# A change to a kernel

A Trainium2 kernel in Tile. Each change is traced through the code before it is run; then its result is given, and at the end why.

## The inputs

From the reference program:

~~~python
D_MODEL = 1024
BATCH = 1
SEQ = 256
DEPTH = 2
N_MIXERS = 2
ATTN_HEADS = 16
ATTN_HEAD_DIM = D_MODEL // ATTN_HEADS
ROT_DIM = ATTN_HEAD_DIM // 4
ROPE_THETA = 500000.0
MOBA_BLOCK = 256
MOBA_TOPK = 3
Q_CHUNK = 64
MLSTM_HEADS = 8
MLSTM_QK_DIM = D_MODEL // (2 * MLSTM_HEADS)
MLSTM_V_DIM = D_MODEL // MLSTM_HEADS
MLSTM_CHUNK = 64
GATE_SOFTCAP = 15.0
MLSTM_IN_WIDTH = 2 * MLSTM_HEADS * MLSTM_QK_DIM + MLSTM_HEADS * MLSTM_V_DIM + D_MODEL + 2 * MLSTM_HEADS
D_FF = ((8 * D_MODEL + 3 * 256 - 1) // (3 * 256)) * 256
RMS_EPS = 1e-6
kernel_name = "hybrid_moba_mlstm_swiglu"
_drawn_inputs = setup_inputs
def setup_inputs(seed: int = 0) -> dict:
    key = jax.random.key(seed)
    ks = jax.random.split(key, 16)
    n_attn = (DEPTH + 1) // 2
    n_mlstm = DEPTH // 2
    out_scale = (2 * DEPTH) ** -0.5
    def dense(k, shape, fan_in, scale=1.0):
        return jax.random.normal(k, shape, jnp.float32) * (scale * fan_in ** -0.5)
    def gain(k, shape):
        return 1.0 + 0.02 * jax.random.normal(k, shape, jnp.float32)
    x = jax.random.normal(ks[0], (BATCH, SEQ, D_MODEL), jnp.float32)
    attn_norm = gain(ks[1], (n_attn, D_MODEL))
    attn_w_qkv = dense(ks[2], (n_attn, D_MODEL, 3 * D_MODEL), D_MODEL)
    attn_w_o = dense(ks[3], (n_attn, D_MODEL, D_MODEL), D_MODEL, out_scale)
    mlstm_norm = gain(ks[4], (n_mlstm, D_MODEL))
    mlstm_w_in = dense(ks[5], (n_mlstm, D_MODEL, MLSTM_IN_WIDTH), D_MODEL)
    i_bias = 0.1 * jax.random.normal(ks[6], (n_mlstm, MLSTM_HEADS), jnp.float32)
    f_bias = (jnp.linspace(3.0, 6.0, MLSTM_HEADS, dtype=jnp.float32)[None, :]
              + 0.1 * jax.random.normal(ks[7], (n_mlstm, MLSTM_HEADS), jnp.float32))
    mlstm_b_gates = jnp.concatenate([i_bias, f_bias], axis=-1)
    mlstm_head_norm = gain(ks[8], (n_mlstm, D_MODEL))
    mlstm_w_out = dense(ks[9], (n_mlstm, D_MODEL, D_MODEL), D_MODEL, out_scale)
    ffn_norm = gain(ks[10], (DEPTH, D_MODEL))
    ffn_w_gate_up = dense(ks[11], (DEPTH, D_MODEL, 2 * D_FF), D_MODEL)
    ffn_w_down = dense(ks[12], (DEPTH, D_FF, D_MODEL), D_FF, out_scale)
    final_norm = gain(ks[13], (D_MODEL,))
    return {"x": x, "attn_norm": attn_norm, "attn_w_qkv": attn_w_qkv, "attn_w_o": attn_w_o,
            "mlstm_norm": mlstm_norm, "mlstm_w_in": mlstm_w_in, "mlstm_b_gates": mlstm_b_gates,
            "mlstm_head_norm": mlstm_head_norm, "mlstm_w_out": mlstm_w_out,
            "ffn_norm": ffn_norm, "ffn_w_gate_up": ffn_w_gate_up, "ffn_w_down": ffn_w_down,
            "final_norm": final_norm}
def setup_inputs(seed=0):
    import zlib
    import numpy as np
    out = dict(_drawn_inputs(seed))
    spreads = {}
    factors = {'attn_norm': 8.0,
     'mlstm_norm': 4.339,
     'mlstm_head_norm': 8.0,
     'ffn_norm': 4.773,
     'final_norm': 2.739}
    for name, (base, spread) in spreads.items():
        noise = np.random.default_rng([zlib.crc32(name.encode()), seed]).standard_normal(out[name].shape)
        drawn = base * np.exp(spread * noise) if base else spread * noise
        out[name] = __import__('jax').numpy.asarray(drawn.astype(out[name].dtype))
    for name, factor in factors.items():
        out[name] = (out[name] * factor).astype(out[name].dtype)
    return out
~~~

## The kernel

This version passes the check below. Parts that the changes do not touch are left out, as marked.

~~~python
from contextlib import ExitStack
import concourse.bass as bass
import concourse.tile as tile
from concourse import mybir
from concourse._compat import with_exitstack
F32 = mybir.dt.float32
F32R = mybir.dt.float32r
BF16 = mybir.dt.bfloat16
AF = mybir.ActivationFunctionType
ALU = mybir.AluOpType
PSUM = bass.MemoryType.PSUM
P = 128
S = 256
NF = 8
# ... lines 15 to 23 stand in the diff
def unit_names():
# ... lines 25 to 31 stand in the diff
        for j in range(4, NJ):
            while nd <= j - LAG and j >= 6:
                n.append((f"d{l}", nd // 2, nd % 2))
# ... lines 35 to 43 stand in the diff
    nc = tc.nc
    names = unit_names()
    index = {n: i for i, n in enumerate(names)}
    const = ctx.enter_context(tc.tile_pool(name="const", bufs=1))
    raw_pool = ctx.enter_context(tc.tile_pool(name="raw", bufs=RAW))
    w_pool = ctx.enter_context(tc.tile_pool(name="wsplit", bufs=8))
    xp = ctx.enter_context(tc.tile_pool(name="xp", bufs=1))
    sm = ctx.enter_context(tc.tile_pool(name="small", bufs=2))
    ps_pool = ctx.enter_context(tc.tile_pool(name="ps", bufs=4, space=PSUM))
    acc_pool = ctx.enter_context(tc.tile_pool(name="acc", bufs=4, space=PSUM))
    ctx.enter_context(tc.manual_schedule(engines={mybir.EngineType.PE}))
    def ps_tile():
        return ps_pool.tile([P, 512], F32, name="ps", tag="ps")
    def acc_tile():
        return acc_pool.tile([P, 512], F32, name="acc", tag="acc")
    warm = const.tile([P, S], BF16, name="warm")
    nc.gpsimd.memset(warm, 0.0)
    wps = acc_tile()
    for _ in range(WARM):
        nc.tensor.matmul(wps[:, 0:S], lhsT=warm[:, 0:P], rhs=warm, start=True, stop=True)
    dummy = const.tile([P, 1], F32, name="dummy")
# ... lines 65 to 101 stand in the diff
        prefetch(c + 1 + look)
        return split[c]
    tcos = tab_t[:, C_COS:C_COS + S]
    tsin = tab_t[:, C_SIN:C_SIN + S]
    amask = tab_t[:, C_AMASK:C_AMASK + S]
    ident = tab_t[:, C_ID:C_ID + P]
    meancol = const.tile([P, 1], F32, name="meancol")
# ... lines 109 to 111 left out
    def mm(o, lhsT, rhs, start, stop):
        nc.tensor.matmul(o, lhsT=lhsT, rhs=rhs, start=start, stop=stop, skip_group_check=True)
    def mm3(o, a, b, start, stop):
        mm(o, a[0], b[0], start, False)
        mm(o, a[0], b[1], False, False)
        mm(o, a[1], b[0], False, stop)
    class Norm:
        def __init__(self, col):
            self.col = col
# ... lines 121 to 126 stand in the diff
            nc.vector.scalar_tensor_tensor(out=self.l[:, f], in0=X[:, f], scalar=wc,
                                           in1=self.h[:, f].bitcast(F32), op0=ALU.mult, op1=ALU.subtract)
        def square(self, f):
            if self.ssum is None:
                self.ssum = sm.tile([P, S], F32, name="ssum", tag="ssum", bufs=1)
                nc.gpsimd.tensor_mul(self.ssum, X[:, f], X[:, f])
            else:
                sq = sm.tile([P, S], F32, name="sq", tag="sq")
                nc.gpsimd.tensor_mul(sq, X[:, f], X[:, f])
                nc.gpsimd.tensor_add(self.ssum, self.ssum, sq)
        def mean(self):
            ms = acc_tile()
            for t in range(2):
                mm(ms[:, t:t + 1], self.ssum[:, t * P:(t + 1) * P], meancol, True, True)
            self.r = sm.tile([P, 2], F32, name="r", tag="r")
            nc.vector.tensor_scalar(self.r, ms[:, 0:2], EPS, None, op0=ALU.add)
            nc.gpsimd.tensor_tensor(out=self.r, in0=self.r, in1=mhalf, op=ALU.pow)
        def rows(self):
            pb = acc_tile()
            for t in range(2):
                nc.tensor.transpose(pb[:, t * P:(t + 1) * P], self.r[:, t:t + 1].to_broadcast([P, P]), ident)
            self.R = sm.tile([P, S], F32, name="R", tag="R")
            nc.scalar.copy(self.R, pb[:, 0:S])
        def R2(self):
            return self.R.unsqueeze(1).to_broadcast([P, 2, S])
        def x(self, f):
# ... lines 153 to 212 stand in the diff
    fin = {}
    def final_part(b):
        xs = X[:, 2 * b:2 * b + 2].rearrange("p f t -> p (f t)")
        if b in (0, 3):
            fin[b] = sm.tile([P, 512], F32, name="fss", tag=f"fss{b}", bufs=1)
            nc.scalar.activation(fin[b], xs, AF.Square)
        else:
            sq = sm.tile([P, 512], F32, name="fsq", tag="fsq", bufs=1)
# ... lines 221 to 224 left out
        ms = ps_tile()
# ... lines 226 to 233 left out
        pb = ps_tile()
        for t in range(2):
            nc.tensor.transpose(pb[:, t * P:(t + 1) * P], r[:, t:t + 1].to_broadcast([P, P]), ident)
        for f in range(NF):
            nc.vector.scalar_tensor_tensor(out=X[:, f], in0=X[:, f], scalar=vt[:, V_FINAL + f:V_FINAL + f + 1],
                                           in1=pb[:, 0:S], op0=ALU.mult, op1=ALU.mult)
            if f % 2:
# ... lines 241 to 254 stand in the diff
        nc.vector.tensor_sub(u[:, 512:1024], mv, u[:, 0:512].bitcast(F32))
        st = pool.tile([P, 2, 768], F32R, name="stk", tag="stk", bufs=bufs)
        for hh in range(2):
            r = slice(hh * 64, hh * 64 + 64)
            nc.sync.dma_start(out=st[0:64, hh].bitcast(F32), in_=u[r, 0:768].bitcast(F32))
            nc.sync.dma_start(out=st[64:128, hh, 0:512].bitcast(F32), in_=u[r, 512:1024].bitcast(F32))
            nc.sync.dma_start(out=st[64:128, hh, 512:768].bitcast(F32), in_=u[r, 0:256].bitcast(F32))
        return st
    def dots(o, T, a0, na, m0, nm):
        a = T[:, 256 + a0:256 + a0 + na]
        mm(o, a, T[:, m0:m0 + nm], True, False)
        mm(o, a, T[:, 512 + m0:512 + m0 + nm], False, True)
    with ExitStack() as actx:
        ap = actx.enter_context(tc.tile_pool(name="attn", bufs=3))
        ap1 = actx.enter_context(tc.tile_pool(name="attn1", bufs=1))
# ... lines 270 to 273 left out
        VT = ap1.tile([P, 2, 16, P], F32R, name="VT")
        swap = [8 + i if i < 8 else i - 8 if i < 16 else i for i in range(32)]
        st = {}
        def rotary(hp, bank):
            b3 = bank.rearrange("p (g t) -> p g t", g=2)
            qk = ap.tile([P, 512], F32, name="qk", tag="qk", bufs=2)
# ... lines 280 to 286 left out
        def v_evict(n0, banks):
            for t in range(2):
                src = banks[t].rearrange("p (h two d) -> p h two d", two=2, d=64)
                dst = VT[:, t, n0 * 8:n0 * 8 + 8].rearrange("p (h two) d -> p h two d", two=2)
                for o in range(2):
                    hs, ls = slice(o * 64, o * 64 + 64), slice(64 - o * 64, 128 - o * 64)
                    nc.scalar.activation(dst[:, :, o, hs], src[:, :, o], AF.Copy, scale=n.r[:, t:t + 1])
                    nc.vector.scalar_tensor_tensor(out=dst[:, :, o, ls], in0=src[:, :, o], scalar=n.r[:, t:t + 1],
# ... lines 295 to 342 stand in the diff
                nc.scalar.copy(o[r, :], po[q, hh * S:(hh + 1) * S])
                nc.vector.tensor_add(o[r, :], po[r, hh * S:(hh + 1) * S], o[r, :])
            oh = ap.tile([P, S], F32R, name="oh", tag="oh", bufs=2)
            ol = ap.tile([P, S], F32R, name="ol", tag="ol", bufs=2)
# ... lines 347 to 404 stand in the diff
            t = fp.tile([P, 512], F32, name="tgu", tag="tgu", bufs=2)
            nc.vector.tensor_mul(t.rearrange("p (g t) -> p g t", g=2), bank.rearrange("p (g t) -> p g t", g=2),
                                 n.R2())
            s = fp.tile([P, S], F32, name="sil", tag="sil", bufs=2)
            nc.scalar.activation(s, t[:, 0:S], AF.Silu)
            hd = fp.tile([P, S], F32, name="hd", tag="hd", bufs=2)
            nc.vector.tensor_mul(hd, s, t[:, S:512])
            hh = fp.tile([P, S], F32R, name="hh", tag="hh", bufs=7)
            hl = fp.tile([P, S], F32R, name="hl", tag="hl", bufs=7)
            nc.scalar.copy(hh, hd)
            nc.vector.tensor_sub(hl, hd, hh.bitcast(F32))
            hid[j] = (hh, hl)
        banks = first_block(f"gu{l}", n)
        for j in range(4):
            post(j, banks[j])
        acc = []
        def down(j):
            if not acc:
                acc.extend(acc_tile() for _ in range(4))
            out_tiles(acc, unit(f"d{l}", j // 2, j % 2), hid.pop(j), j == 0, False)
        nd = 0
        for j in range(4, NJ):
# ... lines 427 to 439 stand in the diff
        mp = mctx.enter_context(tc.tile_pool(name="ml", bufs=2))
        m1 = mctx.enter_context(tc.tile_pool(name="ml1", bufs=1))
        gw = m1.tile([P, NF, 16], F32, name="gw")
        nc.scalar.dma_start(out=gw, in_=wg)
        gwh = m1.tile([P, NF, 16], F32R, name="gwh")
        gwl = m1.tile([P, NF, 16], F32R, name="gwl")
# ... lines 446 to 458 stand in the diff
        nc.gpsimd.memset(VV[:, :, :, 128:129].bitcast(F32), 1.0)
        nc.gpsimd.memset(VV[:, :, :, 257:258].bitcast(F32), 0.0)
        og = m1.tile([P, 2, 1024], F32, name="og")
        banks = first_block("mqk", n)
        mst = {}
        for hp in range(4):
            qkt = m1.tile([P, 512], F32, name=f"mqk{hp}")
# ... lines 466 to 473 left out
        def v_evict2(i, banks):
            for t in range(2):
                src = banks[t].rearrange("p (h d) -> p h d", d=P)
                vh = VV[:, t, 4 * i:4 * i + 4, 0:P]
                vl = VV[:, t, 4 * i:4 * i + 4, 129:257]
                nc.scalar.activation(vh, src, AF.Copy, scale=n.r[:, t:t + 1])
                nc.vector.scalar_tensor_tensor(out=vl, in0=src, scalar=n.r[:, t:t + 1], in1=vh.bitcast(F32),
                                               op0=ALU.mult, op1=ALU.subtract)
        G = m1.tile([P, 2, 16], F32, name="G")
        logf = m1.tile([P, 2, 8], F32, name="logf")
# ... lines 484 to 490 stand in the diff
                nc.vector.scalar_tensor_tensor(out=G[:, t], in0=tp[:, t * 16:(t + 1) * 16], scalar=n.r[:, t:t + 1],
                                               in1=vt[:, V_BIAS:V_BIAS + 16], op0=ALU.mult, op1=ALU.add)
            nc.scalar.activation(G, G, AF.Tanh, scale=1.0 / 15.0)
            nc.vector.tensor_scalar(G, G, 15.0, None, op0=ALU.mult)
            gf = G[:, :, 8:16]
            e = m1.tile([P, 2, 8], F32, name="ge")
            nc.vector.scalar_tensor_tensor(out=e, in0=gf, scalar=-1.0, in1=gf, op0=ALU.mult, op1=ALU.max)
# ... lines 498 to 506 left out
            nc.vector.tensor_scalar(p, z2, 2.0 / 17.0, None, op0=ALU.mult)
            for c in (15, 13, 11, 9, 7, 5, 3, 1):
                nc.vector.scalar_tensor_tensor(out=p, in0=p, scalar=2.0 / c, in1=z2 if c > 1 else z, op0=ALU.add,
                                               op1=ALU.mult)
            nc.vector.scalar_tensor_tensor(out=logf, in0=gf, scalar=0.0, in1=p, op0=ALU.min, op1=ALU.subtract)
        zrow = m1.tile([8, S], F32, name="zrow")
        nc.gpsimd.memset(zrow, 0.0)
# ... lines 514 to 525 stand in the diff
            rows = m1.tile([8, 512], F32, name="rows", tag="rows")
            nc.scalar.copy(rows, rp[0:8, :])
            nc.vector.tensor_tensor_scan(mrow, rows[:, 0:S], rows[:, S:512], 0.0, ALU.add, ALU.max)
            for t in range(2):
                sl = slice(t * P, (t + 1) * P)
                nc.vector.tensor_tensor_scan(frow[:, sl], rows[:, sl], zrow[:, sl], 0.0, ALU.add, ALU.add)
            nc.vector.tensor_sub(frow, frow, mrow)
            nc.scalar.copy(AR[0:8, P:384], frow)
            nc.scalar.copy(AR[0:8, 0:P], frow[:, P:S])
# ... lines 535 to 546 stand in the diff
            E = mp.tile([P, 384], F32, name="E", tag="E", bufs=2)
            for i, b in enumerate((1, 0, 2)):
                nc.scalar.activation(E[:, i * P:(i + 1) * P], ep[:, i * P:(i + 1) * P], AF.Exp,
# ... lines 550 to 555 stand in the diff
            dots(sp[:, 0:P], T, P, P, P, P)
            nc.vector.scalar_tensor_tensor(out=E, in0=sp[:, 0:384], scalar=0.125, in1=E, op0=ALU.mult, op1=ALU.mult)
            ph = mp.tile([P, 384], F32R, name="mph", tag="mph", bufs=3)
            pl = mp.tile([P, 384], F32R, name="mpl", tag="mpl", bufs=3)
            nc.scalar.copy(ph, E)
# ... lines 561 to 586 stand in the diff
            ym[h] = y
        yt = {}
        def heads_c(h):
            y = ym.pop(h)
# ... lines 591 to 598 stand in the diff
                                           op1=ALU.subtract)
            yt[h] = (yh, yl)
        def o_evict(i, banks):
            rh = sm.tile([P, 2], F32, name="rh", tag="rh")
            nc.vector.tensor_scalar(rh, n.r, 0.5, None, op0=ALU.mult)
            for t in range(2):
# ... lines 605 to 637 stand in the diff
    import numpy as np
    t = np.zeros((P, C_END), np.float32)
    pos = np.arange(S, dtype=np.float32)
    inv = np.float32(500000.0) ** (-np.arange(0, 16, 2, dtype=np.float32) / np.float32(16))
    ang = pos[:, None] * inv.astype(np.float32)[None, :]
    cos, sin = np.cos(ang).T, np.sin(ang).T
# ... lines 644 to 652 left out
    t[:, C_EMASK:C_EMASK + S] = np.tile(np.where(i <= j, 0.0, -30000.0), (1, 2))
# ... lines 654 to 659 left out
def _chunks(d):
# ... lines 661 to 663 left out
    def pair(a, ca, cb, h):
        u = np.stack([cols(a, ca, ca + P), cols(a, cb, cb + P)], axis=2)
        return u[:, 4 * h:4 * h + 4].reshape(P, 1024)
    def wide(a, c0, i, h):
        k = (i % 2) * 4 + h * 2
        return cols(a, c0 + (i // 2) * 512, c0 + (i // 2) * 512 + 512)[:, k:k + 2].reshape(P, 1024)
    def rows(a, i, h):
        return a[(2 * i + h) * P:(2 * i + h + 1) * P]
# ... lines 672 to 694 stand in the diff
    return np.stack(out)
def kernel(**inputs):
    import numpy as np
    import concourse.bacc as bacc
    from concourse.bass_utils import run_bass_kernel_spmd
    d = {k: np.asarray(v) for k, v in inputs.items()}
    def col(v):
# ... lines 702 to 723 left out
~~~

## The check

Each version is built for the chip and then run in the instruction-level simulator with its race detector on. The run must end, and the outputs must be finite and agree with the reference within bounds. A version can fail by a data race, a semaphore race, a deadlock, NaN or inf, wrong values, a read of memory that it has not written, or a refusal by the build. The simulator fills memory that was never written with NaN and refuses most reads of bytes that still belong to an earlier tile. Tile gives a tile its slot at its first write; tiles of one tag take their slots in the order in which the code first writes them, while other ready work may be reordered; a deadlock over slots is found when the kernel is built.

## Change 1, to the kernel above

~~~diff
--- before.py
+++ after.py
@@ -15,9 +15,9 @@
 NJ = 22
 EPS = 1e-6
 LOOK = 4
-RAW = 6
+RAW = 4
 LAG = 5
-WARM = 40
+WARM = 20
 C_COS, C_SIN, C_AMASK, C_ID = 0, 256, 512, 768
 C_EMASK, C_TRIU, C_TRIS, C_ID2, C_END = 896, 1152, 1280, 1408, 1416
 V_ATTN, V_FFN0, V_MLSTM, V_FFN1, V_FINAL, V_HEAD, V_BIAS, V_END = 0, 8, 16, 24, 32, 40, 48, 64
@@ -25,7 +25,7 @@
     def each(name, ids):
         return [(name, i, h) for i in ids for h in range(2)]
     def outer(name):
-        return [(name, i, h) for h in range(2) for i in range(4)]
+        return [(name + "*", k, 0) for k in range(NF)]
     def ffn(l):
         n = outer(f"gu{l}")
         nd = 0
@@ -35,9 +35,10 @@
                 nd += 1
             n += each(f"gu{l}", [j])
         return n + [(f"d{l}", i // 2, i % 2) for i in range(nd, NJ)]
-    n = each("aqk", range(4)) + each("av", range(2)) + each("aqk", range(4, 8)) + each("av", range(2, 4))
+    n = outer("aqk") + each("av", (0, 1)) + each("aqk", (4, 5, 6)) + each("av", (2, 3)) + each("aqk", (7,))
     n += each("ao", range(4)) + ffn(0)
-    n += outer("mqk") + each("mv", range(4)) + each("mo", range(4)) + each("mout", range(4)) + ffn(1)
+    n += outer("mqk") + each("mv", (0, 1)) + each("mo", (0, 1)) + each("mv", (2, 3)) + each("mo", (2, 3))
+    n += each("mout", range(4)) + ffn(1)
     return n
 @with_exitstack
 def trunk_kernel(ctx: ExitStack, tc: tile.TileContext, x, w, wg, vec, tab, out):
@@ -65,37 +66,33 @@
     nc.scalar.activation(dummy, warm[:, 0:1], AF.Exp)
     X = xp.tile([P, NF, S], F32, name="X")
     vt = const.tile([P, V_END], F32, name="vt")
-    tab_t = const.tile([P, C_EMASK], F32, name="tab_t")
+    tab_t = const.tile([P, C_END], F32, name="tab_t")
     raws = []
     split = {}
-    pieces = {0: 4, 1: 2}
     def load(upto):
         while len(raws) < min(upto, len(names)):
             c = len(raws)
             raw = raw_pool.tile([P, 1024], F32, name="raw", tag="raw")
-            step = 1024 // min(pieces.get(c, 1), 2)
-            for o in range(0, 1024, step):
-                nc.sync.dma_start(out=raw[:, o:o + step], in_=w[c][:, o:o + step])
-                if c < 2:
-                    f = (2 * c + o // step) * 2
-                    nc.sync.dma_start(out=X[:, f:f + 2], in_=x[:, f:f + 2])
+            o = 0
+            if c == 0:
+                nc.sync.dma_start(out=raw[:, 0:S], in_=w[c][:, 0:S])
+                o = S
+            if c < NF:
+                nc.sync.dma_start(out=X[:, c], in_=x[:, c])
+            nc.sync.dma_start(out=raw[:, o:], in_=w[c][:, o:])
+            if c == 3:
+                nc.sync.dma_start(out=tab_t, in_=tab)
             raws.append(raw)
     def prefetch(upto):
         for c in range(len(split), min(upto, len(names))):
-            load(c + RAW)
+            load(c + RAW - 1)
             wh = w_pool.tile([P, 1024], F32R, name="wh", tag="wh")
             wl = w_pool.tile([P, 1024], F32R, name="wl", tag="wl")
-            step = 1024 // pieces.get(c, 1)
-            for o in range(0, 1024, step):
-                sl = slice(o, o + step)
+            for sl in (slice(0, S), slice(S, 1024)) if c == 0 else (slice(0, 1024),):
                 nc.scalar.copy(wh[:, sl], raws[c][:, sl])
                 nc.vector.tensor_sub(wl[:, sl], raws[c][:, sl], wh[:, sl].bitcast(F32))
-                if c < 2:
-                    k = 2 * (c * 2 + o // 512)
-                    if o % 512 == 0:
-                        n0.feed(k)
-                    if (o + step) % 512 == 0:
-                        n0.feed(k + 1)
+                if c < NF and sl.start == 0:
+                    n0.feed(c)
             split[c] = (wh, wl)
     def unit(name, i, h, look=LOOK):
         c = index[(name, i, h)]
@@ -121,6 +118,7 @@
             self.h = xp.tile([P, NF, S], F32R, name="xh", tag="xh")
             self.l = xp.tile([P, NF, S], F32R, name="xl", tag="xl")
             self.ssum = None
+            self.order = ExitStack()
         def feed(self, f):
             wc = vt[:, self.col + f:self.col + f + 1]
             nc.scalar.activation(self.h[:, f], X[:, f], AF.Copy, scale=wc)
@@ -153,60 +151,89 @@
             return (self.h[:, f], self.l[:, f])
         def xt(self, f, t):
             return (self.h[:, f, t * P:(t + 1) * P], self.l[:, f, t * P:(t + 1) * P])
-    def pair_block(name, ids, banks, n, wk, look=LOOK):
-        us = {}
-        for k in wk:
-            for i, b in zip(ids, banks):
-                if (i, k // 4) not in us:
-                    us[i, k // 4] = unit(name, i, k // 4, look)
-                u = us[i, k // 4]
+    def pair_block(name, i, n, bank):
+        for k in range(NF):
+            if k % 4 == 0:
+                u = unit(name, i, k // 4)
+            for g in range(2):
+                o = (k % 4) * S + g * P
+                mm3(bank[:, g * S:(g + 1) * S], (u[0][:, o:o + P], u[1][:, o:o + P]), n.x(k),
+                    k == 0 and g == 0, k == NF - 1)
+            yield
+    def first_block(name, n):
+        banks = [ps_tile() for _ in range(4)]
+        for k in range(NF):
+            u = unit(name + "*", k, 0)
+            for i in range(4):
                 for g in range(2):
-                    o = (k % 4) * S + g * P
-                    mm3(b[:, g * S:(g + 1) * S], (u[0][:, o:o + P], u[1][:, o:o + P]), n.x(k),
+                    o = i * S + g * P
+                    mm3(banks[i][:, g * S:(g + 1) * S], (u[0][:, o:o + P], u[1][:, o:o + P]), n.x(k),
                         k == 0 and g == 0, k == NF - 1)
-    def first_block(name, n, nb=4, outer=True):
-        banks = [ps_tile() for _ in range(nb)]
-        if outer:
-            pair_block(name, range(nb), banks, n, range(7))
-            n.mean()
-            pair_block(name, range(nb), banks, n, range(7, 8))
-        else:
-            for i in range(nb):
-                pair_block(name, [i], [banks[i]], n, range(8))
-                if i == 1:
-                    n.mean()
-        n.rows()
+            if k == 0:
+                n.order.close()
+            if k == 5:
+                n.mean()
+            if k == 6:
+                n.rows()
         return banks
-    def tok_block(name, i0, n):
+    def tok_block(name, i0, n, evict):
         banks = [acc_tile() for _ in range(2)]
-        for hf in range(2):
-            for k in range(4):
-                if k % 2 == 0:
-                    u = unit(name, i0 + hf, k // 2)
-                for t in range(2):
-                    wh, wl = (a[:, (k % 2) * 512:(k % 2 + 1) * 512] for a in u)
-                    mm3(banks[t], n.xt(hf * 4 + k, t), (wh, wl), hf == 0 and k == 0, hf == 1 and k == 3)
-            yield banks
+        for k in range(NF):
+            if k % 2 == 0:
+                u = unit(name, i0 + k // 4, k // 2 % 2)
+            for t in range(2):
+                wh, wl = (a[:, (k % 2) * 512:(k % 2 + 1) * 512] for a in u)
+                mm3(banks[t], n.xt(k, t), (wh, wl), k == 0, k == NF - 1)
+                yield
+        evict(i0 // 2, banks)
+    class Stream:
+        def __init__(self, *gens):
+            self.gens = list(gens)
+        def fill(self, steps):
+            while steps > 0 and self.gens:
+                ready, gen = self.gens[0]
+                if not ready():
+                    return
+                self.gens[0] = (always, gen)
+                if next(gen, self) is self:
+                    self.gens.pop(0)
+                else:
+                    steps -= 1
+    def always():
+        return True
     def out_tiles(acc, u, rhs, first, last, fs=range(NF)):
         for f in fs:
             o = f * P
             mm3(acc[f // 2][:, (f % 2) * S:(f % 2 + 1) * S], (u[0][:, o:o + P], u[1][:, o:o + P]), rhs,
                 first and f % 2 == 0, last)
+    def out_steps(acc, name, i, src):
+        for b in range(4):
+            if b == 0:
+                if i == 0:
+                    acc.extend(acc_tile() for _ in range(4))
+                u, rhs = unit(name, i // 2, i % 2), src.pop(i)
+            out_tiles(acc, u, rhs, i == 0, False, fs=(2 * b, 2 * b + 1))
+            yield
     def residual(acc, b):
         xs = X[:, 2 * b:2 * b + 2].rearrange("p f t -> p (f t)")
         nc.vector.tensor_add(xs, xs, acc[b])
     def finish(acc, steps, col):
         n = Norm(col) if col is not None else None
+        if n is not None:
+            n.order.enter_context(
+                tc.manual_schedule(engines={mybir.EngineType.DVE, mybir.EngineType.Activation}))
         for b in range(4):
             for i, (u, rhs) in enumerate(steps):
                 out_tiles(acc, u, rhs, False, i == len(steps) - 1, fs=(2 * b, 2 * b + 1))
             residual(acc, b)
             if n is None:
                 final_part(b)
-            else:
-                n.feed(2 * b)
-                n.feed(2 * b + 1)
+            elif b > 0:
+                n.feed(2 * b - 2)
+                n.feed(2 * b - 1)
         if n is not None:
+            n.feed(6)
+            n.feed(7)
             for f in range(NF):
                 n.square(f)
         return n
@@ -241,14 +268,10 @@
                 nc.sync.dma_start(out=out[:, f - 1:f + 1], in_=X[:, f - 1:f + 1])
     n = n0 = Norm(V_ATTN)
     nc.sync.dma_start(out=vt, in_=vec)
-    load(2)
-    nc.sync.dma_start(out=tab_t, in_=tab[:, 0:C_EMASK])
-    prefetch(2)
+    prefetch(NF - 1)
     for f in range(NF):
         n.square(f)
-    banks = first_block("aqk", n, outer=False)
-    tab2 = const.tile([P, C_END - C_EMASK], F32, name="tab2")
-    nc.scalar.dma_start(out=tab2, in_=tab[:, C_EMASK:C_END])
+    banks = first_block("aqk", n)
     def stacks(pool, mv, bufs, ubufs=2):
         u = pool.tile([P, 1024], F32R, name="u", tag="u", bufs=ubufs)
         nc.scalar.copy(u[:, 0:512], mv)
@@ -295,48 +318,49 @@
                                                    in1=dst[:, :, o, hs].bitcast(F32), op0=ALU.mult,
                                                    op1=ALU.subtract)
         pr = {}
-        def scores(hp):
-            T = st.pop(hp)
-            for hh in range(2):
-                sc = ps_tile()
-                dots(sc[:, 0:P], T[:, hh], 0, P, 0, P)
-                dots(sc[:, P:384], T[:, hh], P, P, 0, S)
-                mx = sm.tile([P, 2], F32, name="mx", tag="mx")
-                ss = sm.tile([P, 2], F32, name="ss", tag="ss")
-                pt = ap.tile([P, 384], F32, name="p", tag="p", bufs=4)
-                for t, sl, ms in ((0, slice(0, P), slice(P, S)), (1, slice(P, 384), slice(0, S))):
-                    nc.vector.tensor_tensor_reduce(out=pt[:, sl], in0=sc[:, sl], in1=amask[:, ms], scale=-0.125,
-                                                   scalar=3.0e38, op0=ALU.add, op1=ALU.min,
-                                                   accum_out=mx[:, t:t + 1])
-                    nc.scalar.activation(pt[:, sl], pt[:, sl], AF.Exp, bias=mx[:, t:t + 1], scale=-1.0,
-                                         accum_out=ss[:, t:t + 1])
-                nc.vector.reciprocal(ss, ss)
-                for t, sl in ((0, slice(0, P)), (1, slice(P, 384))):
-                    nc.gpsimd.tensor_scalar(pt[:, sl], pt[:, sl], ss[:, t:t + 1], None, op0=ALU.mult)
-                pr[2 * hp + hh] = pt
+        def scores(h):
+            T = st[h // 2][:, h % 2]
+            sc = ps_tile()
+            dots(sc[:, 0:P], T, 0, P, 0, P)
+            dots(sc[:, P:384], T, P, P, 0, S)
+            mx = sm.tile([P, 2], F32, name="mx", tag="mx", bufs=3)
+            ss = sm.tile([P, 2], F32, name="ss", tag="ss", bufs=3)
+            pt = ap.tile([P, 384], F32, name="p", tag="p", bufs=4)
+            for t, sl, ms in ((0, slice(0, P), slice(P, S)), (1, slice(P, 384), slice(0, S))):
+                nc.vector.tensor_tensor_reduce(out=pt[:, sl], in0=sc[:, sl], in1=amask[:, ms], scale=-0.125,
+                                               scalar=3.0e38, op0=ALU.add, op1=ALU.min, accum_out=mx[:, t:t + 1])
+                nc.scalar.activation(pt[:, sl], pt[:, sl], AF.Exp, bias=mx[:, t:t + 1], scale=-1.0,
+                                     accum_out=ss[:, t:t + 1])
+            nc.vector.reciprocal(ss, ss)
+            for t, sl in ((0, slice(0, P)), (1, slice(P, 384))):
+                nc.gpsimd.tensor_scalar(pt[:, sl], pt[:, sl], ss[:, t:t + 1], None, op0=ALU.mult)
+            pr[h] = pt
         pT = {}
-        def transposes(hp):
-            for h in (2 * hp, 2 * hp + 1):
-                pt = pr.pop(h)
-                tp = ps_tile()
-                for i in range(3):
-                    nc.tensor.transpose(tp[:, i * P:(i + 1) * P], pt[:, i * P:(i + 1) * P], ident)
-                ph = ap.tile([P, 384], F32R, name="ph", tag="ph", bufs=3)
-                pl = ap.tile([P, 384], F32R, name="pl", tag="pl", bufs=3)
-                nc.scalar.copy(ph, tp[:, 0:384])
-                nc.vector.tensor_sub(pl, tp[:, 0:384], ph.bitcast(F32))
-                pT[h] = (ph, pl)
+        def transposes(h):
+            pt = pr.pop(h)
+            tp = ps_tile()
+            for i in range(3):
+                nc.tensor.transpose(tp[:, i * P:(i + 1) * P], pt[:, i * P:(i + 1) * P], ident)
+            ph = ap.tile([P, 384], F32R, name="ph", tag="ph", bufs=3)
+            pl = ap.tile([P, 384], F32R, name="pl", tag="pl", bufs=3)
+            nc.scalar.copy(ph, tp[:, 0:384])
+            nc.vector.tensor_sub(pl, tp[:, 0:384], ph.bitcast(F32))
+            pT[h] = (ph, pl)
         ot = {}
-        def values(hp):
-            po = ps_tile()
-            for hh in range(2):
-                h = 2 * hp + hh
-                c = hh * S
-                a = pT.pop(h)
-                mm(po[:, c:c + S], VT[:, 0, h], a[0][:, 0:S], True, False)
-                mm(po[:, c:c + S], VT[:, 0, h], a[1][:, 0:S], False, False)
-                mm(po[:, c + P:c + S], VT[:, 1, h], a[0][:, S:384], False, False)
-                mm(po[:, c + P:c + S], VT[:, 1, h], a[1][:, S:384], False, True)
+        pair = {}
+        def values(h):
+            hp, hh = h // 2, h % 2
+            if hh == 0:
+                pair[hp] = ps_tile()
+            po = pair[hp]
+            c = hh * S
+            a = pT.pop(h)
+            mm(po[:, c:c + S], VT[:, 0, h], a[0][:, 0:S], True, False)
+            mm(po[:, c:c + S], VT[:, 0, h], a[1][:, 0:S], False, False)
+            mm(po[:, c + P:c + S], VT[:, 1, h], a[0][:, S:384], False, False)
+            mm(po[:, c + P:c + S], VT[:, 1, h], a[1][:, S:384], False, True)
+            if hh == 0:
+                return
             o = ap.tile([P, S], F32, name="o", tag="o", bufs=2)
             for hh in range(2):
                 r, q = slice(hh * 64, hh * 64 + 64), slice(64 - hh * 64, 128 - hh * 64)
@@ -347,58 +371,24 @@
             nc.scalar.copy(oh, o)
             nc.vector.tensor_sub(ol, o, oh.bitcast(F32))
             ot[hp] = (oh, ol)
-        acc = []
-        def wo(hp):
-            if not acc:
-                acc.extend(acc_tile() for _ in range(4))
-            out_tiles(acc, unit("ao", hp // 2, hp % 2), ot.pop(hp), hp == 0, False)
         def qk(hp):
             b = ps_tile()
-            pair_block("aqk", [hp], [b], n, range(8))
+            yield from pair_block("aqk", hp, n, b)
             rotary(hp, b)
         for hp in range(4):
             rotary(hp, banks[hp])
-        for b in tok_block("av", 0, n):
-            pass
-        v_evict(0, b)
-        qk(4)
-        scores(0)
-        qk(5)
-        scores(1)
-        transposes(0)
-        qk(6)
-        scores(2)
-        transposes(1)
-        values(0)
-        qk(7)
-        scores(3)
-        transposes(2)
-        values(1)
-        for i, b in enumerate(tok_block("av", 2, n)):
-            if i == 0:
-                scores(4)
-                transposes(3)
-                values(2)
-        v_evict(1, b)
-        wo(0)
-        scores(5)
-        transposes(4)
-        values(3)
-        wo(1)
-        scores(6)
-        transposes(5)
-        values(4)
-        wo(2)
-        scores(7)
-        transposes(6)
-        values(5)
-        wo(3)
-        transposes(7)
-        values(6)
-        wo(4)
-        values(7)
-        wo(5)
-        n = finish(acc, [(unit("ao", 3, i), ot.pop(6 + i)) for i in range(2)], V_FFN0)
+        acc = []
+        main = Stream((always, tok_block("av", 0, n, v_evict)), *[(always, qk(hp)) for hp in (4, 5, 6)],
+                      (always, tok_block("av", 2, n, v_evict)), (always, qk(7)),
+                      *[((lambda hp=hp: hp in ot), out_steps(acc, "ao", hp, ot)) for hp in range(7)])
+        main.fill(14)
+        for i in range(16 + 5):
+            for f, h, q in ((scores, i, 1), (transposes, i - 2, 1), (values, i - 5, 2)):
+                if 0 <= h < 16:
+                    f(h)
+                main.fill(q)
+        main.fill(99)
+        n = finish(acc, [(unit("ao", 3, 1), ot.pop(7))], V_FFN0)
     def ffn(l, n, fp, col):
         hid = {}
         def post(j, bank):
@@ -427,13 +417,15 @@
             while nd <= j - LAG and j >= 6:
                 down(nd)
                 nd += 1
-            b = ps_tile() if j > 5 else acc_tile()
-            pair_block(f"gu{l}", [j], [b], n, range(8))
+            b = ps_tile() if j > 4 else acc_tile()
+            for _ in pair_block(f"gu{l}", j, n, b):
+                pass
             post(j, b)
-        while nd < NJ - 2:
+        last = (NJ - 1,) if col is not None else (NJ - 2, NJ - 1)
+        while nd < last[0]:
             down(nd)
             nd += 1
-        return finish(acc, [(unit(f"d{l}", j // 2, j % 2), hid.pop(j)) for j in (NJ - 2, NJ - 1)], col)
+        return finish(acc, [(unit(f"d{l}", j // 2, j % 2), hid.pop(j)) for j in last], col)
     with tc.tile_pool(name="ffn0", bufs=2) as fp:
         n = ffn(0, n, fp, V_MLSTM)
     with ExitStack() as mctx:
@@ -446,13 +438,13 @@
         nc.scalar.copy(gwh, gw)
         nc.vector.tensor_sub(gwl, gw, gwh.bitcast(F32))
         emask = m1.tile([P, S], BF16, name="emask")
-        nc.gpsimd.tensor_copy(emask, tab2[:, 0:S])
+        nc.gpsimd.tensor_copy(emask, tab_t[:, C_EMASK:C_EMASK + S])
         idb = m1.tile([P, P], BF16, name="idb")
         nc.gpsimd.tensor_copy(idb, ident)
-        triu = tab2[:, C_TRIU - C_EMASK:C_TRIU - C_EMASK + P]
-        tris = tab2[:, C_TRIS - C_EMASK:C_TRIS - C_EMASK + P]
+        triu = tab_t[:, C_TRIU:C_TRIU + P]
+        tris = tab_t[:, C_TRIS:C_TRIS + P]
         sel = m1.tile([P, 8], F32R, name="sel")
-        nc.gpsimd.tensor_copy(sel, tab2[:, C_ID2 - C_EMASK:C_ID2 - C_EMASK + 8])
+        nc.gpsimd.tensor_copy(sel, tab_t[:, C_ID2:C_ID2 + 8])
         AR = m1.tile([P, 384], F32R, name="AR")
         nc.gpsimd.memset(AR.bitcast(F32), 0.0)
         VV = m1.tile([P, 2, 8, 258], F32R, name="VV")
@@ -484,7 +476,7 @@
         bias = m1.tile([P, 3, 8], F32, name="bias")
         em = m1.tile([P, 2, 8], F32, name="em")
         def gates_1():
-            tp = acc_tile()
+            tp = ps_tile()
             for t in range(2):
                 nc.tensor.transpose(tp[:, t * 16:(t + 1) * 16], graw[:, t * P:(t + 1) * P], ident[0:16, 0:16])
             for t in range(2):
@@ -514,12 +506,12 @@
         mrow = m1.tile([8, S], F32, name="mrow")
         frow = m1.tile([8, S], F32, name="frow")
         def gates_2():
-            fp = acc_tile()
+            fp = ps_tile()
             mm(fp[:, 0:16], triu, logf.rearrange("p a b -> p (a b)"), True, True)
             mm(fp[:, 16:24], tris, logf[:, 0], True, True)
             nc.vector.tensor_sub(bias[:, 0:2], G[:, :, 0:8], fp[:, 0:16].rearrange("p (a b) -> p a b", a=2))
             nc.vector.tensor_add(bias[:, 2], G[:, 0, 0:8], fp[:, 16:24])
-            rp = acc_tile()
+            rp = ps_tile()
             for t in range(2):
                 nc.tensor.transpose(rp[0:8, t * P:(t + 1) * P], logf[:, t], ident)
                 nc.tensor.transpose(rp[0:8, S + t * P:S + (t + 1) * P], G[:, t, 0:8], ident)
@@ -535,12 +527,12 @@
             nc.vector.tensor_sub(AR[32:40, P:384], frow, AR[0:8, P:384].bitcast(F32))
             nc.vector.tensor_sub(AR[32:40, 0:P], frow[:, P:S], AR[0:8, 0:P].bitcast(F32))
         def gates_3():
-            mp_ = acc_tile()
+            mp_ = ps_tile()
             for t in range(2):
                 nc.tensor.transpose(mp_[:, t * 8:(t + 1) * 8], mrow[:, t * P:(t + 1) * P], ident[0:8, 0:8])
             nc.scalar.activation(em.rearrange("p a b -> p (a b)"), mp_[:, 0:16], AF.Exp, scale=-2.0)
         pmat = {}
-        def heads_a(h):
+        def heads_e(h):
             ep = ps_tile()
             mm(ep[:, 0:384], sel[:, h:h + 1].to_broadcast([P, P]), AR, True, False)
             mm(ep[:, 0:S], idb, emask, False, True)
@@ -550,6 +542,9 @@
                                      bias=bias[:, b, h:h + 1])
             if h % 2 == 0:
                 mst["now"] = stacks(mp, mst[h // 2], 2, 1)
+            pmat[h] = E
+        def heads_a(h):
+            E = pmat[h]
             T = mst["now"][:, h % 2]
             sp = ps_tile()
             dots(sp[:, P:384], T, 0, P, 0, S)
@@ -561,26 +556,30 @@
             nc.vector.tensor_sub(pl, E, ph.bitcast(F32))
             pmat[h] = (ph, pl)
         ym = {}
-        def heads_b(h):
-            ph, pl = pmat.pop(h)
-            hp_ = mp.tile([P, 2, 129], F32, name="hpre", tag="hpre", bufs=2)
+        hpre = {}
+        def heads_b(h, t):
+            if t == 0:
+                hpre[h] = (mp.tile([P, 2, 129], F32, name="hpre", tag="hpre", bufs=2),
+                           sm.tile([P, 8], F32, name="hsc", tag="hsc", bufs=3))
+            ph, pl = pmat[h]
+            hp_, sc = hpre[h]
             sq = mp.tile([P, P], F32, name="hsq", tag="hsq", bufs=1)
-            sc = sm.tile([P, 8], F32, name="hsc", tag="hsc", bufs=3)
             ssq, d2, rs = sc[:, 0:2], sc[:, 2:4], sc[:, 4:6]
-            for t, blocks in ((0, ((P, 0),)), (1, ((S, 0), (0, 1)))):
-                nb = ps_tile()
-                for i, (o, s) in enumerate(blocks):
-                    mm(nb[:, 0:258], ph[:, o:o + P], VV[:, s, h], i == 0, False)
-                    mm(nb[:, 0:258], pl[:, o:o + P], VV[:, s, h], False, i == len(blocks) - 1)
-                nc.scalar.copy(hp_[:, t], nb[:, 128:257])
-                nc.vector.tensor_add(hp_[:, t, 1:129], nb[:, 0:P], hp_[:, t, 1:129])
-                nc.scalar.activation(sq, hp_[:, t, 1:129], AF.Square, scale=128.0 ** -0.5,
-                                     accum_out=ssq[:, t:t + 1])
+            blocks = ((P, 0),) if t == 0 else ((S, 0), (0, 1))
+            nb = ps_tile()
+            for i, (o, s) in enumerate(blocks):
+                mm(nb[:, 0:258], ph[:, o:o + P], VV[:, s, h], i == 0, False)
+                mm(nb[:, 0:258], pl[:, o:o + P], VV[:, s, h], False, i == len(blocks) - 1)
+            nc.scalar.copy(hp_[:, t], nb[:, 128:257])
+            nc.vector.tensor_add(hp_[:, t, 1:129], nb[:, 0:P], hp_[:, t, 1:129])
+            nc.scalar.activation(sq, hp_[:, t, 1:129], AF.Square, scale=128.0 ** -0.5, accum_out=ssq[:, t:t + 1])
+            if t == 0:
+                return
             nc.vector.tensor_mul(d2, hp_[:, :, 0], hp_[:, :, 0])
             nc.vector.tensor_tensor(out=d2, in0=d2, in1=em[:, :, h], op=ALU.max)
             nc.vector.scalar_tensor_tensor(out=rs, in0=d2, scalar=EPS, in1=ssq, op0=ALU.mult, op1=ALU.add)
             nc.gpsimd.tensor_tensor(out=rs, in0=rs, in1=mhalf, op=ALU.pow)
-            y = mp.tile([P, 2, P], F32, name="y", tag="y", bufs=2)
+            y = mp.tile([P, 2, P], F32, name="y", tag="y", bufs=3)
             for t in range(2):
                 nc.vector.scalar_tensor_tensor(out=y[:, t], in0=hp_[:, t, 1:129], scalar=rs[:, t:t + 1],
                                                in1=og[:, t, h * P:(h + 1) * P], op0=ALU.mult, op1=ALU.mult)
@@ -591,8 +590,8 @@
             tp = ps_tile()
             for t in range(2):
                 nc.tensor.transpose(tp[:, t * P:(t + 1) * P], y[:, t], ident)
-            yh = mp.tile([P, S], F32R, name="yh", tag="yh", bufs=2)
-            yl = mp.tile([P, S], F32R, name="yl", tag="yl", bufs=2)
+            yh = mp.tile([P, S], F32R, name="yh", tag="yh", bufs=3)
+            yl = mp.tile([P, S], F32R, name="yl", tag="yl", bufs=3)
             hn = vt[:, V_HEAD + h:V_HEAD + h + 1]
             nc.scalar.activation(yh, tp[:, 0:S], AF.Copy, scale=hn)
             nc.vector.scalar_tensor_tensor(out=yl, in0=tp[:, 0:S], scalar=hn, in1=yh.bitcast(F32), op0=ALU.mult,
@@ -605,33 +604,25 @@
                 o = og[:, t, i * 512:(i + 1) * 512]
                 nc.scalar.activation(o, banks[t], AF.Tanh, scale=rh[:, t:t + 1])
                 nc.vector.tensor_scalar(o, o, 0.5, 0.5, op0=ALU.mult, op1=ALU.add)
-        def seq(gen, *fs):
-            for b, f in zip(gen, fs):
-                if f:
-                    f()
-            return b
-        v_evict2(0, seq(tok_block("mv", 0, n), gates_1, None))
-        v_evict2(1, seq(tok_block("mv", 2, n), gates_2, None))
+        acc = []
+        main = Stream((always, tok_block("mv", 0, n, v_evict2)), (always, tok_block("mo", 0, n, o_evict)),
+                      (always, tok_block("mv", 2, n, v_evict2)), (always, tok_block("mo", 2, n, o_evict)),
+                      *[((lambda h=h: h in yt), out_steps(acc, "mout", h, yt)) for h in range(7)])
+        main.fill(8)
+        gates_1()
+        main.fill(10)
+        gates_2()
+        main.fill(6)
         gates_3()
-        heads_a(0)
-        o_evict(0, seq(tok_block("mo", 0, n), lambda: heads_a(1), None))
-        heads_b(0)
-        o_evict(1, seq(tok_block("mo", 2, n), lambda: heads_a(2), lambda: heads_b(1)))
-        acc = [acc_tile() for _ in range(4)]
-        def wout(h):
-            out_tiles(acc, unit("mout", h // 2, h % 2), yt.pop(h), h == 0, False)
-        heads_a(3)
-        heads_c(0)
-        for h in range(8):
-            if h + 4 < 8:
-                heads_a(h + 4)
-            if h + 2 < 8:
-                heads_b(h + 2)
-            if h + 1 < 8:
-                heads_c(h + 1)
-            if h < 6:
-                wout(h)
-        n = finish(acc, [(unit("mout", 3, i), yt.pop(6 + i)) for i in range(2)], V_FFN1)
+        main.fill(2)
+        for i in range(8 + 3):
+            for f, h, q in ((heads_c, i - 3, 1), (heads_e, i, 2), (lambda h: heads_b(h, 0), i - 2, 1),
+                            (heads_a, i, 2), (lambda h: heads_b(h, 1), i - 2, 1)):
+                if 0 <= h < 8:
+                    f(h)
+                main.fill(q)
+        main.fill(99)
+        n = finish(acc, [(unit("mout", 3, 1), yt.pop(7))], V_FFN1)
     with tc.tile_pool(name="ffn1", bufs=2) as fp:
         ffn(1, n, fp, None)
 def _tables():
@@ -672,23 +663,27 @@
     wq, wo = d["attn_w_qkv"][0], d["attn_w_o"][0]
     wi, wu = d["mlstm_w_in"][0], d["mlstm_w_out"][0]
     out = []
+    pairs = {"aqk": (wq, 1024, 0), "mqk": (wi, 0, 512)}
+    for l in range(2):
+        pairs[f"gu{l}"] = (d["ffn_w_gate_up"][l], 0, 2816)
     for n, i, h in unit_names():
-        if n == "aqk":
-            c = pair(wq, 1024 + i * P, i * P, h)
+        if n.endswith("*"):
+            a, ca, cb = pairs[n[:-1]]
+            c = np.stack([a[i * P:(i + 1) * P, c0:c0 + 512].reshape(P, 4, P) for c0 in (ca, cb)], axis=2)
+            c = c.reshape(P, 1024)
+        elif n in pairs:
+            a, ca, cb = pairs[n]
+            c = pair(a, ca + i * P, cb + i * P, h)
         elif n == "av":
             c = wide(wq, 2048, i, h)
         elif n == "ao":
             c = rows(wo, i, h)
-        elif n == "mqk":
-            c = pair(wi, i * P, 512 + i * P, h)
         elif n == "mv":
             c = wide(wi, 1024, i, h)
         elif n == "mo":
             c = wide(wi, 2048, i, h)
         elif n == "mout":
             c = rows(wu, i, h)
-        elif n.startswith("gu"):
-            c = pair(d["ffn_w_gate_up"][int(n[2])], i * P, 2816 + i * P, h)
         else:
             c = rows(d["ffn_w_down"][int(n[1])], i, h)
         out.append(c)
~~~

### Trace

1. Hunks in order.
 - Constants: `RAW` 6 to 4, `WARM` 40 to 20.
 - `unit_names`: `outer` emits eight row chunks named `name + "*"`; aqk/av and mv/mo are reordered.
 - Loading: `tab_t` widened to `C_END`; X and table DMAs moved into `load`; lookahead now `load(c + RAW - 1)`.
 - `Norm` gains `order`; `finish` opens a manual order on DVE and Activation, and `first_block` closes it.
 - `pair_block` and the new `out_steps` are generators, as `tok_block` already was; `Stream` runs them (in ffn a plain loop runs `pair_block`).
 - Attention is per head (tags `mx`, `ss`, `p`, `ph`, `pl`, `ps`); the `st` and `pair` dicts hold tiles longer.
 - ffn: j=5 uses a ps bank; `last` has one step when a norm follows.
 - mLSTM: gates use ps; `heads_e` is split off; `heads_b` runs per t; `y`, `yh`, `yl` get three buffers.
 - Host `_chunks`: the star chunks.

2. Do host and kernel agree on a star chunk? `reshape(P, 4, P)` stacked on axis 2 gives [P, 4, 2, 128], so block (i, g) begins at i*256 + g*128. The kernel reads `o = i * S + g * P`. For aqk the bases are (1024, 0), as the removed call had. Chunk k holds rows k*128 on, matching `n.x(k)`. Agreement.

3. Is `unit` called in name order? Attention: star 0..7, av (0,0)(0,1)(1,0)(1,1), aqk 4, 5, 6, av 2, 3, aqk 7, then ao 0..6 and `unit("ao", 3, 1)`. This is the name list. mLSTM runs mv 0,1, mo 0,1, mv 2,3, mo 2,3, mout, again equal. ffn takes downs at the same j as the list; the tail is d up to 20, then 21. One stream makes all interleaved unit calls, so no overtaking arises.

4. Weight slots: `unit(c)` prefetches through c+4; eight slots mean chunk c+4 reuses c-4, whose matmuls are earlier in PE order. Raw: splitting c loads through c+2, which reuses slot c-2, already split. Start: `prefetch(7)` splits 0..6 and loads 0..8, so every X[:, 0..7] and `tab_t` (c==3) is written before the squares. `n0.feed(7)` comes from `unit(k=3)`, which calls `prefetch(8)`; `n.x(7)` is read at k=7. At c=0 the slice starting at 0 triggers feed once. Written before read.

5. Space: raw loses two 4 KiB slots. `y` grows by 1 KiB, `yh`/`yl` by 1 KiB each; `mx`, `ss` trivially; the tables merge without growth. No new pressure.

6. PSUM flags: each `first_block` bank begins with start at k=0, g=0; g=1 finds clear bits and overwrites. The Trainium skill's PSUM page says a first matmul clears bits, not data, over the whole bank. In `values`, the odd head's start therefore keeps the even head's completed half. The qk bank, po, sc and tp each have their own one-bank tile, and PE is in code order. Accumulation stays intact.

7. Does the attention stream read a dict key too early? `fill(14)` takes 14 of av's 16 steps; each i adds four.
 - i=0 ends with the av0 eviction and qk(4) k=0,1. rotary(4) comes at i=2, rotary(5) at i=4, rotary(6) at i=6, the second av eviction at i=10, rotary(7) at i=12.
 - scores(8) at i=8, scores(14) at i=14 and values(8) at i=13 all come later.
 - `ot[0]` appears at i=6, before its out step at i=12.
 No missing key.

8. Slots there. `p` has four: scores(i) needs transposes(i-4), issued at i-2. `ph` has three: transposes(i-2) needs the slot of head i-5, whose values call comes just after in the same i. Can that lock? PE passes the transposes with tp parked in one bank; values(i-5) reads an older `ph`. The other banks are po, the qk bank and sc; sc drains through DVE into a free `p`, and an ending qk bank drains through rotary. A bank can be had, values runs, and the copy proceeds. Closed by `ps_pool` `bufs=4`.

9. `oh` has two slots, and out steps begin only at i=12. Pair 2 (i=10) waits in `o`; pair 3 (i=12) takes the second `o`. Neither needs its po any longer. hp 0 finishes at i=13, freeing `oh`, and pair 4 needs `o` at i=14. Later hps consume one per iteration. It holds. The `stk` depth is in left-out lines; with three slots st(4) waits for scores(3) at i=3, and no earlier PE instruction depends on st(4).

10. acc: the two av groups use two banks each, evicted before `acc.extend` takes four. ffn j=4 uses acc and is posted before down(0) at j=6. In mLSTM, mv and mo hold at most four between them. Mean and rows draw on acc after `residual` releases it. Four suffice.

11. mLSTM: 26 steps before the loop, seven per i. og half 0 is evicted at the end of i=0; heads_b(0,1) reads at i=2. mv2 evicts at i=3, mo2 at i=5; heads_b(4) is at i=6. `heads_e(h)` sets `pmat[h]` and `mst["now"]`, and `heads_a(h)` follows before `heads_e(h+1)`. `ph` of h is read by heads_b(h,1) at h+2, before heads_a(h+3). `yh(3)` at i=6 needs out step 0, complete at i=5 (the four remaining steps). Ordered.

12. The manual DVE/Activation order spans residuals, feeds, pool exits, the gw load and split, and one prefetch. Could code order lock? Each feed needs the old `xh`/`xl` readers, all earlier in code order; the prefetch needs chunk c-4; gw needs the closed attention pools, whose readers are earlier. Each waits backward only. `n.order.close()` runs at k=0 for every norm, and n0's stack is empty. How the builder treats a context left open across pool exits is not printed; nothing visible shows a refusal.

13. Weighing: no fault was followed to a failure. The riskiest access is the `ph` rewrite with three slots against values three heads back, closed by the four PSUM banks and in-order PE. Residual doubt lies in the overlapping manual order. The forecast is a pass.

Verdict before the run: it passes the check (chance of passing: 79 in 100).

### Result

The version passed the check.

## Why change 1 passed

A near version read memory that it had not written, or went out of bounds:

~~~text
RuntimeError: Attempt to read data for psum tensor acc_1350 (id: 45) accessed memory that's potentially conflicting with
  - acc_523 (line 59, id: 9)
~~~

From that version to this one:

~~~diff
--- before.py
+++ after.py
@@ -57,5 +57,5 @@
         return ps_pool.tile([P, 512], F32, name="ps", tag="ps")
     def acc_tile():
-        import traceback; t_ = acc_pool.tile([P, 512], F32, name="acc", tag="acc"); print("ACC", t_.name, [(f.name, f.lineno) for f in traceback.extract_stack()[-4:-1]]); return t_
+        return acc_pool.tile([P, 512], F32, name="acc", tag="acc")
     warm = const.tile([P, S], BF16, name="warm")
     nc.gpsimd.memset(warm, 0.0)
@@ -195,4 +195,5 @@
                 if not ready():
                     return
+                self.gens[0] = (always, gen)
                 if next(gen, self) is self:
                     self.gens.pop(0)
~~~

The easiest place to break is the readiness test in `fill`. `out_steps` runs `src.pop(i)` in its first step, so the predicate `hp in ot` is true before that step and false after it. `self.gens[0] = (always, gen)` retires the test once the generator has been admitted, and the other three steps run.

The near version lacks that line. By the code, its `ao` stream stops after one step of pair 0: one of 7 × 4 = 28 steps. `main.fill(99)` then returns at once, with only `acc[0]` started. `finish` goes on with `out_tiles(acc, u, rhs, False, ...)`, so `acc[1]` to `acc[3]` are first touched by matmuls without start. Such a matmul adds to what the bank holds where the written bit is set, as the Trainium skill's PSUM page says.

That fits the message: a read for `acc_1350` meets memory of the earlier tile `acc_523`. Likely `acc_1350` is one of those three; the message does not name the call. The other differing hunk only removes a print.

The deciding rule comes from the code: the four steps of the first pair must start every bank before anything accumulates there. On a chip the near version would likely give wrong sums (not run).

The trace in hindsight. The forecast was right, but no step examined the line that decides the case. Step 7 came nearest: it proved that `ot[0]` appears at i=6, before the out step at i=12, yet never asked what `hp in ot` returns after `src.pop(i)`. Step 6 covered starts for the `first_block` and `values` banks, not for the four `acc` banks.

Its counts hold: 14 steps plus four per iteration in attention, 26 plus seven in mLSTM, chunk c+4 over c-4. One clause of step 1 is false: the X DMAs were already in `load`, and only the table DMA moved there; no later step rests on it. Step 9 rested partly on the left-out `stk` depth, and step 12 on unprinted builder behaviour. The pass settles for the checker the doubts over the overlapping manual order and the `ph` and `oh` slots.

To carry over. When a generator is gated by a predicate on a dict that its own first step pops, check that the gate is not tested again after that step, and that every accumulator bank gets its start matmul.
